# A change to a kernel

A Trainium2 kernel in raw Bass. Each change is traced through the code before it is run; then its result is given, and at the end why.

## The inputs

From the reference program:

~~~python
D_MODEL = 1024
BATCH = 1
SEQ = 512
DEPTH = 1
HEAD_DIM = 64
GROUP_WIDTH = D_MODEL // 4
MIX_WIDTH = 4 * GROUP_WIDTH
N_GROUP_HEADS = GROUP_WIDTH // HEAD_DIM
SHORT_CONV_K = 3
DSWA_CONFIGS = ((128, 1), (512, 4), (2048, 16))
POOL_WINDOWS = (2, 4, 8, 16)
POOL_GROUP = GROUP_WIDTH // len(POOL_WINDOWS)
ROPE_THETA = 500000.0
ROPE_DIM = HEAD_DIM // 4
Q_BLOCK = 128
MEM_LEN = 256
XA_HEADS = 4
XA_HEAD_DIM = D_MODEL // XA_HEADS
D_FF = ((8 * D_MODEL // 3 + 127) // 128) * 128
FFN_CONV_K = 3
RMS_EPS = 1e-6
NEG_INF = -1e30
FORGET_BIAS_INIT = 3.0
N_IN = 3 * GROUP_WIDTH + 3 * GROUP_WIDTH + 3 * GROUP_WIDTH + N_GROUP_HEADS + GROUP_WIDTH
DEPTH_2 = 2
N_A = DEPTH_2 // 2
N_B = DEPTH_2 - N_A
CHUNK = 128
D_GATE = D_MODEL
N_GROUPS = 8
GROUP_DIM = D_GATE // N_GROUPS
N_HEADS = 8
V_DIM = 2 * HEAD_DIM
QK_WIDTH = N_HEADS * 2 * HEAD_DIM
V_WIDTH = N_HEADS * V_DIM
D_FF_2 = int(math.ceil(8 * D_MODEL / 3 / 256) * 256)
EPS = 1e-6
_drawn_inputs = setup_inputs
def setup_inputs(seed=0):
    out = dict(first_inputs(seed))
    for name, value in second_inputs(seed + 1).items():
        if name != "x":
            out[name + "_2"] = value
    return out
def setup_inputs(seed=0):
    import zlib
    import numpy as np
    out = dict(_drawn_inputs(seed))
    spreads = {}
    factors = {'b_forget': 64.0,
     'pool_scale': 5.366,
     'g_xa': 8.0,
     'g_mem': 8.0,
     'g_ffn': 3.279,
     'b_norm_2': 3.349,
     'b_lambda_2': 5.808,
     'b_subln_2': 3.457}
    for name, (base, spread) in spreads.items():
        noise = np.random.default_rng([zlib.crc32(name.encode()), seed]).standard_normal(out[name].shape)
        drawn = base * np.exp(spread * noise) if base else spread * noise
        out[name] = __import__('jax').numpy.asarray(drawn.astype(out[name].dtype))
    for name, factor in factors.items():
        out[name] = (out[name] * factor).astype(out[name].dtype)
    return out
~~~

## The kernel

This version passes the check below. Parts that the changes do not touch are left out, as marked.

~~~python
import math
from contextlib import ExitStack
import numpy as np
import concourse.bass as bass
from concourse import mybir
F32 = mybir.dt.float32
F32R = mybir.dt.float32r
I32 = mybir.dt.int32
ALU = mybir.AluOpType
ACT = mybir.ActivationFunctionType
AX = mybir.AxisListType
P = 128
D = 1024
S = 512
# ... lines 15 to 17 left out
TB = S // P
# ... lines 19 to 21 left out
G = D // 4
# ... lines 23 to 26 left out
N_DIFF = 8
# ... lines 28 to 38 left out
EARLY_PANELS = 3
XA_ITEMS = XA_HEADS * TB
XQ_FIRST = 3
# ... lines 42 to 47 left out
UNITS = (("w_in", 2 * KC + 5), ("w_out_early", LAST), ("mem_k", KC), ("mem_v", KC), ("w_out", LAST), ("xq", KC), ("xo_early", LAST), ("xo", LAST),
         ("up", 2 * FC), ("down", FC), ("a_v", KC), ("a_u", KC), ("a_out", KC), ("gu0", 2 * FC), ("down0", FC),
         ("kv_v", KC), ("qk", 2 * KC), ("bo_early", LAST), ("bo", LAST), ("gu1", 2 * FC), ("down1", FC))
# ... lines 51 to 57 left out
    if MOVED[0] <= u < MOVED[1]:
        return u + MOVED[2] - MOVED[1]
    return u - LAST if MOVED[1] <= u < MOVED[2] else u
PARAMS = (("g_mix", KC), ("g_xa", KC), ("g_mem", KC), ("g_ffn", KC), ("a_norm", KC), ("ffn_norm0", KC),
          ("kv_norm", KC), ("b_norm", KC), ("ffn_norm1", KC), ("g_first", KC), ("a_gain", KC), ("g_final", KC), ("a_v_norm", KC),
          ("b_forget", 1), ("w_sconv", 3 * GC), ("pool_scale", GC), ("w_ffconv", 3 * 2 * FC), ("b_subln", 1),
          ("eps", 1), ("inv_freq", 1), ("inv_window", GC), ("slopes", N_DIFF))
AT = {}
N_PARAMS = 0
for _name, _n in PARAMS:
    AT[_name] = N_PARAMS
    N_PARAMS += _n
CONSTS = (("ident", P), ("ones", P), ("rope_perm", P), ("causal", P), ("keep", P), ("inv_count", GC * 16),
          ("pick", 2 * N_DIFF - 1))
CAT = {}
N_CONSTS = 0
for _name, _n in CONSTS:
    CAT[_name] = N_CONSTS
    N_CONSTS += _n
TWO_PI = 2.0 * math.pi
TURN_1 = 201.0 / 32.0
TURN_2 = round((TWO_PI - TURN_1) * 2.0 ** 17) / 2.0 ** 17
TURN_3 = round((TWO_PI - TURN_1 - TURN_2) * 2.0 ** 27) / 2.0 ** 27
TURN_4 = TWO_PI - TURN_1 - TURN_2 - TURN_3
ROUNDER = 1.5 * 2.0 ** 23
PI_BELOW = 3.1415925
def bass_two_blocks(nc, weights, x_cols, mem_cols, positions, params, consts, dil_table, head_rows, alibi_table, head_picks,
                    pool_blocks, spatial, spatial_bias, lambdas, out):
    ctx = ExitStack()
    def sem(name):
        return ctx.enter_context(nc.semaphore(name))
    def stage(name, *signals):
        return {s: sem(f"{name}_{s}") for s in signals}
    def at(const, i=None, per=0):
        return const if i is None else const + i * per
    def diff_items(step, depth):
        for n in range(4 * N_DIFF + depth):
            step(n)
# ... lines 96 to 102 stand in the diff
        x = sb("x", [P, KC, S])
        xg_hi = sb("xg_hi", [P, KC, S], F32R)
        xg_lo = sb("xg_lo", [P, KC, S], F32R)
        w_raw = sb("w_raw", [P, 2, D])
        w_hi = sb("w_hi", [P, 2, D], F32R)
        w_lo = sb("w_lo", [P, 2, D], F32R)
        par = sb("par", [P, N_PARAMS])
        r_rows = sb("r_rows", [P, TB])
        rms_rows = sb("rms_rows", [P, TB])
        lam_dot = sb("lam_dot", [P, 2])
        lam_exp = sb("lam_exp", [P, 2])
        lam = sb("lam", [P, 1])
        subln = sb("subln", [P, 1])
        sb("con_to_line", [P, LINE // 4])
        con = sb("con", [P, N_CONSTS])
        sb("r_to_line", [P, LINE // 2])
        r_cols = sb("r_cols", [P, S])
        squares = sb("squares", [P, 2, S])
        square_sum = sb("square_sum", [P, S])
        lam_in = sb("lam_in", [P, 4 * HD])
        s_ctx = ExitStack()
        mix = dict(hi=sb("mix_hi", [P, KC, S], F32R, s_ctx), lo=sb("mix_lo", [P, KC, S], F32R, s_ctx))
        kv_ctx = ExitStack()
        xa = dict(hi=mix["hi"], lo=mix["lo"], k=sb("xa_k", [P, KC, M], F32, kv_ctx), v=sb("xa_v", [P, MB, D], F32, kv_ctx))
        kv_ctx.close()
        rope = dict(
            pos=sb("pos", [P, S], I32, s_ctx), ang=sb("ang", [P, S], F32, s_ctx),
            turns=sb("turns", [P, S], F32, s_ctx), red=sb("red", [P, S], F32, s_ctx),
            cos=sb("cos", [P, S], F32, s_ctx), sin=sb("sin", [P, S], F32, s_ctx),
            prod=sb("rope_prod", [P, S], F32, s_ctx), heads=sb("heads", [P, N_FORGET * P], F32, s_ctx))
        m_ctx = ExitStack()
        mix.update(
            proj=sb("proj", [P, 17, S], F32, m_ctx), v=sb("mix_v", [P, TB, 2 * G], F32, m_ctx),
            dil=sb("dil", [P, BAND], F32, m_ctx),
            c_rows=sb("c_rows", [P, S], F32, m_ctx), nci=sb("nci", [P, TB, N_FORGET], F32, m_ctx))
        memory = dict(
            sq=sb("mem_sq", [P, 2, M], F32, m_ctx), acc=sb("mem_acc", [P, M], F32, m_ctx),
            diagonal=sb("mem_diagonal", [P, M], F32, m_ctx), rms_rows=sb("mem_rms_rows", [P, MB], F32, m_ctx),
# ... lines 141 to 185 left out
        xa.update(q=sb("xa_q", [P, KC, S], F32, c_ctx))
# ... lines 187 to 190 left out
        ffn = dict(
            hi=sb("hid_hi", [P, FC, S], F32R, f_ctx), lo=sb("hid_lo", [P, FC, S], F32R, f_ctx),
            ua=sb("up_a", [P, S + 2], F32, f_ctx), ug=sb("up_g", [P, S + 2], F32, f_ctx),
            ta=sb("conv_a", [P, S], F32, f_ctx), tg=sb("conv_g", [P, S], F32, f_ctx),
            gate=sb("gate", [P, S], F32, f_ctx), h=sb("hid", [P, S], F32, f_ctx))
        f_ctx.close()
        g_ctx = ExitStack()
        sg = dict(
            hi=sb("sg_hi", [P, KC, S], F32R, g_ctx), lo=sb("sg_lo", [P, KC, S], F32R, g_ctx),
            u=sb("sg_u", [P, KC, S], F32, g_ctx), v=sb("sg_v", [P, TB, D], F32, g_ctx),
            v_hi=sb("sg_v_hi", [P, TB, D], F32R, g_ctx), v_lo=sb("sg_v_lo", [P, TB, D], F32R, g_ctx),
            v_sum=sb("sg_v_sum", [P, TB, 2], F32, g_ctx), mean=sb("sg_mean", [P, TB], F32, g_ctx),
            v_sq=sb("sg_v_sq", [P, TB], F32, g_ctx), std=sb("sg_std", [P, TB], F32, g_ctx),
            r=sb("sg_r", [P, TB], F32, g_ctx), to_line=sb("sg_to_line", [P, 3 * LINE // 4], F32, g_ctx), z=sb("sg_z", [P, S], F32, g_ctx),
            w=sb("sp_w", [P, N_SPATIAL * P], F32, g_ctx), w_hi=sb("sp_w_hi", [P, N_SPATIAL * P], F32R, g_ctx),
            w_lo=sb("sp_w_lo", [P, N_SPATIAL * P], F32R, g_ctx), b=sb("sp_b", [P, N_SPATIAL, P], F32, g_ctx))
        first = dict(
            r=sb("first_r", [P, S], F32, g_ctx), r_rows=sb("first_r_rows", [P, TB], F32, g_ctx),
            sums=sb("first_sums", [P, S], F32, g_ctx), sums_rows=sb("first_sums_rows", [P, TB], F32, g_ctx))
        g_ctx.close()
        d_ctx = ExitStack()
        da = dict(v=sb("da_v", [P, TB, D], F32, d_ctx))
        late_ctx = ExitStack()
        da["late"] = sb("da_late", [P, KC, S], F32R, late_ctx)
        late_ctx.close()
        da.update(
            o=sb("da_o", [P, KC, S], F32, d_ctx),
            xb_hi=sb("xb_hi", [P, KC, S], F32R, d_ctx), xb_lo=sb("xb_lo", [P, KC, S], F32R, d_ctx),
            alibi=sb("alibi", [P, BAND], F32, d_ctx), bias=sb("da_bias", [P, 2, BAND], F32, d_ctx),
            k=squares[:, 0, :], q=squares[:, 1, :])
        at3 = attention_buffers("at3", d_ctx, S, S, S, 2 * DIFF_SLOTS, S, S)
        da["zero"] = sb("da_zero", [P, 1], F32, d_ctx)
        at3["second"] = sb("at3_second", [P, 2 * DIFF_SLOTS], F32, d_ctx)
        def turned_pair(h, pair):
            if pair:
                halves = (at3["pt_hi"][:].rearrange("p a n -> p (a n)"), at3["pt_lo"][:].rearrange("p a n -> p (a n)"))
            elif h < N_DIFF - 1:
                halves = (da["late"][:, N_DIFF - 2, :], da["late"][:, N_DIFF - 1, :])
# ... lines 229 to 235 stand in the diff
        def token_rows(g):
            return xg_hi[0:4, 1 + g, :], xg_lo[0:4, 1 + g, :]
        head_picks_r = xg_hi[0:4, 0, :]
        head_r = lam_in
        d_ctx.close()
        o_ctx = ExitStack()
        result = sb("result", [P, KC, S], F32, o_ctx)
        o_ctx.close()
        ps = ctx.enter_context(nc.psum_tensor("ps", [P, 8, S], F32))
        ident = con[:, CAT["ident"]:CAT["ident"] + P]
        ones = con[:, CAT["ones"]:CAT["ones"] + P]
        causal = con[:, CAT["causal"]:CAT["causal"] + P]
        def column(name, c=0, rows=slice(0, P)):
            return par[rows, bass.ds(AT[name] + c, 1)]
        loads = stage("loaded", "input", "second", "rest", "con", "early", "tables", "mem", "spatial", "alibi")
        N_EARLY, N_TABLES = 2, 3
        w_loaded = [sem("weights_loaded_0"), sem("weights_loaded_1")]
        w_hi_ready = sem("weights_hi_ready")
        w_ready = sem("weights_ready")
        used = sem("units_used")
        x_ready = sem("x_ready")
        xg_hi_ready = sem("xg_hi_ready")
        xg_ready = sem("xg_ready")
        sq_ready = sem("squares_ready")
        summed = sem("squares_summed")
        sums_ready = sem("square_sums_ready")
        rms_ready = sem("rms_ready")
        r_ready = sem("r_ready")
        rows_sums_ready = sem("row_square_sums_ready")
        rows_rms_ready = sem("row_rms_ready")
        rows_ready = sem("r_rows_ready")
        w_in = stage("w_in", "evacuated", "v_ready")
        gate = stage("gate", "steps", "abs", "exp", "c", "turned", "rows")
        rot = stage("rope", "steps", "trig", "swapped", "prod", "prod_cos", "done")
        small = stage("mixer", "steps", "conv", "pooled", "product", "hi")
        mix_ready = sem("mix_ready")
        a1 = stage("at1", "staged_hi", "staged", "v_staged", "scores", "least", "exps", "inv", "probs", "turned", "pt_hi", "pt",
                   "pv", "out_hi", "bias", "bias_steps")
        a2 = stage("at2", "staged_hi", "staged", "v_staged", "scores", "least", "exps", "inv", "probs", "turned", "pt_hi", "pt",
                   "pv", "out_hi", "out")
        a3 = stage("at3", "staged_hi", "staged", "v_staged", "scores", "least", "exps", "inv", "second", "weighed", "probs",
                   "turned", "pt_hi", "pt", "pv", "out", "bias", "sq", "summed", "rms", "spread", "normed", "out_hi",
                   "out_lo")
        lams = stage("lambda", "dots", "exps", "done")
        mem = stage("mem", "hi", "lo", "sq", "summed", "sums", "rms", "r", "k_ready", "values", "v_ready")
# ... lines 281 to 284 left out
        a_in = stage("a_in", "scaled", "u", "v", "steps", "v_sq", "std", "normed", "v_hi", "v_lo",
                     "w", "w_hi", "w_lo", "first", "z_done", "z", "product", "hi", "ready")
        kv = stage("kv", "v", "qk", "xb_hi", "xb", "zero")
# ... lines 288 to 294 left out
        NORM = {"mix": 0, "xa": 1, "ffn": 2, "first": 3, "a": 4, "ffn0": 5, "kv": 6, "ffn1": 7, "final": 8}
        SPLIT = {"mix": 0, "xa": 1, "ffn": 2, "first": 3, "ffn0": 4, "kv": 5, "ffn1": 6}
# ... lines 297 to 300 left out
        ROWS = {"mix": 0, "first": 1, "a": 2, "kv": 3}
# ... lines 302 to 356 left out
        def _(pe):
# ... lines 358 to 530 left out
            def weigh(t):
                b, h = t % 8 // 2, t % 2
                pe.wait_ge(a1["pt"], t + 1)
                if t == 1:
                    pe.wait_ge(mem["rms"], 2)
# ... lines 536 to 729 left out
                    spatial_group(2 * (p - SPATIAL_FROM))
                    spatial_group(2 * (p - SPATIAL_FROM) + 1)
            into_residual("a_out", KC, 0, sg["hi"], sg["lo"], a_in["ready"], lambda k: k + 1,
                          {0: (a_in["v"], 8), 2: (a_in["scaled"], KC), 4: (a_in["z"], N_SPATIAL - 3), 5: (a_in["z"], N_SPATIAL - 2),
                           6: (a_in["z"], N_SPATIAL - 1), 7: (a_in["z"], N_SPATIAL)})
            st = ffn_stages["gu"]
            hidden("gu0", "ffn0", st, 0)
            into_residual("down0", FC, 2, ffn["hi"], ffn["lo"], st["hid"], lambda k: k + 1,
                          {0: (r_ready, NORM["ffn0"] + 1), 6: (st["scaled"], 2 * FC - 1), 7: (st["scaled"], 2 * FC)})
            u0 = FIRST["kv_v"]
            for u in range(u0, u0 + 4):
                pe.wait_ge(xg_ready, KC * SPLIT["kv"] + max(4, 2 * (u - u0 + 1)))
                values(u0, u, xg_hi, xg_lo, TB, (2, 3, 4, 5), 2)
                if u == u0 + 1:
                    pe.wait_ge(xg_ready, KC * SPLIT["kv"] + 6)
                    square_sums("kv", 6, 7)
            pe.wait_ge(r_ready, NORM["kv"] + 1)
            pe.wait_ge(rows_ready, ROWS["kv"] + 1)
            pe.wait_ge(x_ready, KC * NORM["kv"])
            for u in range(u0 + 4, u0 + KC):
                values(u0 + 4, u, xg_hi, xg_lo, TB, (6, 7, 0, 1), 2)
            qk0 = FIRST["qk"]
            def half_panel(u, to, hi, lo, half):
                if half == 0:
                    pe.wait_ge(w_ready, u + 1)
                for k in range(KC // 2 * half, KC // 2 * (half + 1)):
                    wh, wl = tile(u % 2, k)
                    mm = product(to, wh, wl, hi[:, k, :], lo[:, k, :], k == 0, k == KC - 1)
                if half:
                    mm.then_inc(used, 1)
            def qk_input(p):
                return (da["xb_hi"], da["xb_lo"]) if p % 2 else (xg_hi, xg_lo)
            pe.wait_ge(kv["v"], 4)
            for p in range(EARLY_PANELS):
                if p == 1:
                    pe.wait_ge(kv["xb"], KC)
                for half in range(2):
                    half_panel(qk0 + p, ps[:, 2 + p, :], *qk_input(p), half)
# ... lines 768 to 779 stand in the diff
                mm.then_inc(a3["spread"], 1)
            def head_spread(h, bank):
                g = h // 4
                if h % 4 == 0:
                    pe.wait_ge(a3["rms"], 4 * g + 5)
                hi, lo = token_rows(g)
                pick = head_picks_r[:, h % 4 * P:(h % 4 + 1) * P]
                nc.tensor.matmul(ps[:, bank, :], pick, hi, start=True, stop=False)
                nc.tensor.matmul(ps[:, bank, :], pick, lo, start=False, stop=True).then_inc(a3["spread"], 1)
# ... lines 789 to 797 stand in the diff
                def scores(n):
                    s, b = n // TB, n % TB
                    if b == 0:
                        pe.wait_ge(a3["staged"], 2 * (s + 1))
                    if n:
                        pe.wait_ge(a3["least"], 2 * n)
                    w = P * (b + 1)
                    qh, ql, kh, kl = (at3[f"{p}{s % 2}"] for p in ("qhi", "qlo", "khi", "klo"))
                    block_ = slice(b * P, (b + 1) * P)
                    for k, (q_, k_) in enumerate(((qh, kh), (qh, kl), (ql, kh))):
                        for h in range(2):
                            rows = slice(HD * h, HD * h + HD)
                            mm = nc.tensor.matmul(ps[:, h, 0:w], q_[rows, block_], k_[rows, 0:w],
                                                  start=k == 0, stop=k == 2)
                            if k == 2:
                                mm.then_inc(a3["scores"], 1)
                def turn(n):
                    b = n % TB
                    pe.wait_ge(a3["probs"], n + 1)
                    if n >= 2:
                        pe.wait_ge(a3["pt"], n - 1)
                    for j in range(b + 1):
                        mm = nc.tensor.transpose(ps[:, 4 + n % 2, j * P:(j + 1) * P],
                                                 at3["e"][:, 2 * (n % DIFF_SLOTS), j * P:(j + 1) * P], ident)
                    mm.then_inc(a3["turned"], 1)
                def weigh(n):
                    s, pair = n // TB, n % TB // 2
                    pe.wait_ge(a3["pt"], n + 1)
                    if pair == 0:
                        pe.wait_ge(a3["v_staged"], s + 1)
                        pe.wait_ge(a3["out"], s + 1)
                    vh, vl = at3[f"vhi{s % 2}"], at3[f"vlo{s % 2}"]
                    hi, lo = turned_pair(s, pair)
                    last = 2 * pair + 1
                    for j in range(last + 1):
                        cols = slice(j * P, (j + 1) * P)
                        one = j == last
                        mm = product(ps[:, 6, (2 * pair + one) * P:2 * (pair + 1) * P].rearrange("p (b n) -> p b n", n=P), vh[:, cols], vl[:, cols],
                                     hi[:, j, one:, :], lo[:, j, one:, :], j == 0, j == last)
                    mm.then_inc(a3["pv"], 1)
                if live(n - 4):
# ... lines 839 to 867 stand in the diff
            head_sums(N_DIFF - 1)
            output_column(5)
            heads_turned(1, 0)
            output_column(6)
            for h, bank in ((4, 1), (5, 2), (6, 0), (7, 1)):
                if h == 7:
                    pe.wait_ge(a3["normed"], 5)
                head_spread(h, bank)
            output_column(7)
            into_residual("bo", KC, 4, da["xb_hi"], da["xb_lo"], a3["out_lo"], lambda k: k + 1,
                          {0: (a3["pt"], 4 * N_DIFF), 2: (a3["out"], N_DIFF + 1), 3: (early["added"], ADDED["bo_early"] + KC - 1),
                           4: (a3["normed"], N_DIFF), 7: (early["added"], ADDED["bo_early"] + KC)}, LAST)
            st = ffn_stages["gu"]
            hidden("gu1", "ffn1", st, 4)
            into_residual("down1", FC, 6, ffn["hi"], ffn["lo"], st["hid"], lambda k: FC + k + 1,
                          {0: (r_ready, NORM["ffn1"] + 1), 6: (st["scaled"], 4 * FC - 1), 7: (st["scaled"], 4 * FC)})
            pe.wait_ge(x_ready, KC * (NORM["final"] - 1) + TB)
            for c in range(0, KC, 2):
                pe.wait_ge(finals["pairs"], c // 2 + 1)
                for b in range(TB):
                    mm = nc.tensor.matmul(ps[:, FINAL_BANKS[b], 0:1], final["squares"][:, c, b * P:(b + 1) * P], ones[:, 0:1],
                                          start=c == 0, stop=c == KC - 2)
            mm.then_inc(sums_ready, 1)
            pe.wait_ge(x_ready, KC * NORM["final"])
            for b in range(TB):
                pe.wait_ge(finals["diagonal"], b + 1)
                mm = nc.tensor.matmul(ps[:, 2, b * P:(b + 1) * P], ones, final["diagonal"][:, b * P:(b + 1) * P],
                                      start=True, stop=True)
            mm.then_inc(finals["spread"], 1)
        @block.scalar
        def _(act):
            def split(u, i=None):
                if u >= N_UNITS:
                    return
                act.wait_ge(w_loaded[u % 2], at(16 * (u // 2 + 1), i, 16))
                if u >= 2:
                    act.wait_ge(used, at(u - 1, i, 2))
                nc.scalar.activation(w_hi[:, u % 2, :], w_raw[:, u % 2, :], ACT.Copy).then_inc(w_hi_ready, 1)
# ... lines 906 to 1061 left out
            def memory_out(t):
                if t == 1:
                    act.wait_ge(mem["sums"], 1)
                    nc.scalar.activation(memory["rms_rows"][:], ps[:, 5, M:M + MB], ACT.Sqrt, bias=column("eps"),
                                         scale=1.0 / D).then_inc(mem["rms"], 1)
                if t == 2:
                    act.wait_ge(mem["sums"], 2)
                    nc.scalar.activation(memory["r_cols"][:], ps[:, 5, 0:M], ACT.Copy).then_inc(mem["rms"], 1)
# ... lines 1070 to 1225 left out
            def v_hi(b):
                act.wait_ge(a_in["normed"], b + 1)
# ... lines 1228 to 1270 left out
            into_residual("down0", FC, "kv", "kv_norm")
# ... lines 1272 to 1275 left out
            norm_rms("kv", 6, 7)
            for h in range(2):
                for u in range(u0 + 4 * h + 2 * (h == 0), u0 + 4 * h + 4):
                    split(u + 2)
                    if h:
                        for c in range(2 * (u - u0 - 4), 2 * (u - u0 - 4) + 2):
                            nc.scalar.activation(da["xb_hi"][:, c, :], x[:, c, :], ACT.Copy,
                                                 scale=column("b_norm", c)).then_inc(kv["xb_hi"], 1)
                act.wait_ge(used, u0 + 4 * h + 4)
                act.wait_ge(rows_ready, ROWS["kv"] + 1)
                for b in range(TB):
                    bank = ((2, 3, 4, 5), (6, 7, 0, 1))[h][b]
                    nc.scalar.activation(da["v"][:, b, h * S:(h + 1) * S], ps[:, bank, :], ACT.Copy,
                                         scale=r_rows[:, b:b + 1]).then_inc(kv["v"], 1)
            qk0 = FIRST["qk"]
            for p in range(EARLY_PANELS):
                split(qk0 + p + 2)
            def diff_item(n):
                def hi(n):
                    act.wait_ge(a3["turned"], n + 1)
                    s, b = n // TB, n % TB
                    if s:
                        act.wait_ge(a3["pv"], 2 * s + b // 2 - 1)
                    w = P * (b + 1)
                    nc.scalar.activation(turned_pair(s, b // 2)[0][:, 0:b + 1, b % 2, :],
                                         ps[:, 4 + n % 2, 0:w].rearrange("p (j n) -> p j n", n=P), ACT.Copy).then_inc(a3["pt_hi"], 1)
                def exp(n):
                    w = P * (n % TB + 1)
                    for h in range(2):
                        k = 2 * (n % DIFF_SLOTS) + h
                        act.wait_ge(a3["least"], 2 * n + h + 1)
                        nc.scalar.activation(at3["e"][:, k, 0:w], at3["e"][:, k, 0:w], ACT.Exp, scale=-1.0,
                                             bias=at3["least"][:, k:k + 1], accum_out=at3["sums"][:, k:k + 1]).then_inc(a3["exps"], 1)
                def second(n):
                    act.wait_ge(a3["second"], n + 1)
                    w = P * (n % TB + 1)
                    k = 2 * (n % DIFF_SLOTS) + 1
                    nc.scalar.activation(at3["e"][:, k, 0:w], at3["e"][:, k, 0:w], ACT.Copy,
                                         scale=at3["second"][:, k:k + 1]).then_inc(a3["weighed"], 1)
                def output(h):
                    act.wait_ge(a3["pv"], 2 * (h + 1))
                    nc.scalar.activation(da["o"][:, h, :], ps[:, 6, :], ACT.Copy).then_inc(a3["out"], 1)
                if live(n - 5):
                    hi(n - 5)
                if n % TB == 2 and live(n - 7):
                    output(n // TB - 2)
                if live(n - 1):
                    exp(n - 1)
# ... lines 1324 to 1349 stand in the diff
                        split(FIRST["bo_early"] + 2 + f)
            def head_square(h):
                act.wait_ge(a3["v_staged"], 1 + h % 2)
                act.wait_ge(a3["out"], h + 2)
                if h >= 2:
                    act.wait_ge(a3["summed"], h - 1)
                nc.scalar.activation(head_squares(h), da["o"][:, h, :].rearrange("p (b t) -> p b t", b=TB),
                                     ACT.Square).then_inc(a3["sq"], 1)
            def heads_rms(g):
                act.wait_ge(a3["summed"], 4 * (g + 1))
                nc.scalar.activation(head_r[:, 16 * g:16 * g + 16], ps[:, 2, 16 * g:16 * g + 16], ACT.Sqrt, bias=column("eps"),
                                     scale=1.0 / P).then_inc(a3["rms"], 1)
            def heads_hi(g):
                act.wait_ge(a3["spread"], 5 * g + 1)
                nc.scalar.activation(token_rows(g)[0], ps[0:4, 3 if g == 0 else 0, :], ACT.Copy).then_inc(a3["rms"], 1)
            def head_hi(h):
                act.wait_ge(a3["normed"], h + 1)
                nc.scalar.activation(da["xb_hi"][:, h, :], da["o"][:, h, :], ACT.Copy).then_inc(a3["out_hi"], 1)
            act.sem_inc(a3["out"], 1)
            diff_items(diff_item, 7)
            head_square(N_DIFF - 1)
            heads_rms(1)
            split(FIRST["bo"])
            heads_hi(1)
            for h in range(4, N_DIFF):
                head_hi(h)
            split(FIRST["bo"] + 1)
            into_residual("bo", LAST, "ffn1", "ffn_norm1")
            swiglu("gu1", "ffn1", 4)
            into_residual("down1", FC, "final", None)
            norm_rms("final")
        @block.vector
        def _(dve):
            def split(u, i=None):
                if u >= N_UNITS:
                    return
                dve.wait_ge(w_hi_ready, at(u + 1, i, 2))
                nc.vector.tensor_tensor(w_lo[:, u % 2, :], w_raw[:, u % 2, :], w_hi[:, u % 2, :].bitcast(F32),
                                        ALU.subtract).then_inc(w_ready, 1)
# ... lines 1389 to 1605 left out
            def memory_out(t):
                if t == 1:
                    dve.wait_ge(mem["rms"], 1)
# ... lines 1609 to 1613 left out
                if t == 2:
                    dve.wait_ge(mem["rms"], 2)
# ... lines 1616 to 1703 left out
            for t in range(XA_ITEMS + 6):
                panel_out = t % 2 == 0 and 0 < t <= 2 * (KC - XQ_FIRST)
                if panel_out:
# ... lines 1707 to 1722 left out
                if panel_out:
# ... lines 1724 to 1818 left out
            def normed(b):
                nc.vector.tensor_scalar(sg["v"][:, b, :], sg["v"][:, b, :], sg["mean"][:, b:b + 1], sg["r"][:, b:b + 1], ALU.add,
                                        ALU.mult).then_inc(a_in["normed"], 1)
# ... lines 1822 to 1846 left out
            normed(0)
            split(u0 + 3)
            normed(1)
            v_lo(0)
            for p in range(2, KC):
                panel_scaled(p)
                if p < TB:
                    normed(p)
# ... lines 1855 to 1894 left out
            into_residual("down0", FC, "kv", "kv_norm", 2)
            nc.vector.memset(da["zero"][:], 0.0).then_inc(kv["zero"], 1)
# ... lines 1897 to 1899 left out
            norm_r("kv", True)
            for u in range(u0 + 2, u0 + KC):
                split(u + 2)
                for c in range(2 * (u - u0 - 4), 2 * (u - u0 - 4) + 2):
                    if c >= 0:
                        dve.wait_ge(kv["xb_hi"], c + 1)
                        nc.vector.scalar_tensor_tensor(out=da["xb_lo"][:, c, :], in0=x[:, c, :], scalar=column("b_norm", c),
                                                       in1=da["xb_hi"][:, c, :].bitcast(F32), op0=ALU.mult,
                                                       op1=ALU.subtract).then_inc(kv["xb"], 1)
            qk0 = FIRST["qk"]
            def panel_out(p, bank):
                dve.wait_ge(used, qk0 + p + 1)
                if p >= 2:
                    dve.wait_ge(a3["staged"], p - 1)
                if p % 2:
                    nc.vector.scalar_tensor_tensor(out=da["q"], in0=ps[:, bank, :], scalar=-HD ** -0.5, in1=r_cols[:],
                                                   op0=ALU.mult, op1=ALU.mult).then_inc(kv["qk"], 1)
                else:
                    scaled(da["k"], bank, kv["qk"])
            for p in range(EARLY_PANELS):
                panel_out(p, 2 + p)
                split(qk0 + p + 2)
            dve.wait_ge(lams["done"], 1)
            def diff_item(n):
                def least(n):
                    s, b = n // TB, n % TB
                    w = P * (b + 1)
                    if n >= DIFF_SLOTS:
                        dve.wait_ge(a3["turned"], n + 1 - DIFF_SLOTS)
                    if b == 0:
                        dve.wait_ge(a3["bias"], s + 1)
                    if n == 0:
                        dve.wait_ge(loads["alibi"], 16)
                    for h in range(2):
                        k = 2 * (n % DIFF_SLOTS) + h
                        dve.wait_ge(a3["scores"], 2 * n + h + 1)
                        nc.vector.tensor_tensor_reduce(at3["e"][:, k, 0:w], ps[:, h, 0:w],
                                                       da["bias"][:, s % 2, S - P - b * P:S - P - b * P + w], 1.0, FAR,
                                                       ALU.add, ALU.min, at3["least"][:, k:k + 1]).then_inc(a3["least"], 1)
                def inverse(n):
                    k = 2 * (n % DIFF_SLOTS)
                    dve.wait_ge(a3["exps"], 2 * n + 2)
                    nc.vector.reciprocal(at3["inv"][:, k:k + 2], at3["sums"][:, k:k + 2]).then_inc(a3["inv"], 1)
                    dve.wait_ge(a3["inv"], n + 1)
                    nc.vector.tensor_scalar(at3["second"][:, k + 1:k + 2], at3["inv"][:, k + 1:k + 2], lam[:, 0:1], None,
                                            ALU.mult).then_inc(a3["second"], 1)
                def probs(n):
                    w = P * (n % TB + 1)
                    k = 2 * (n % DIFF_SLOTS)
                    dve.wait_ge(a3["weighed"], n + 1)
                    nc.vector.scalar_tensor_tensor(out=at3["e"][:, k, 0:w], in0=at3["e"][:, k, 0:w],
                                                   scalar=at3["inv"][:, k:k + 1], in1=at3["e"][:, k + 1, 0:w], op0=ALU.mult,
                                                   op1=ALU.subtract).then_inc(a3["probs"], 1)
                def lo(n):
                    w = P * (n % TB + 1)
                    dve.wait_ge(a3["pt_hi"], n + 1)
                    b = n % TB
                    hi, lo = (half[:, 0:b + 1, b % 2, :] for half in turned_pair(n // TB, b // 2))
# ... lines 1958 to 1964 stand in the diff
                    inverse(n - 2)
                if live(n):
                    least(n)
# ... lines 1968 to 1989 stand in the diff
                for f in (0, 1):
# ... lines 1991 to 2002 stand in the diff
                nc.vector.scalar_tensor_tensor(out=da["o"][:, h, :], in0=da["o"][:, h, :], scalar=subln[:, 0:1],
                                               in1=ps[:, bank, :], op0=ALU.mult, op1=ALU.mult).then_inc(a3["normed"], 1)
            def head_lo(h):
                dve.wait_ge(a3["out_hi"], h + 1)
                nc.vector.tensor_tensor(da["xb_lo"][:, h, :], da["o"][:, h, :], da["xb_hi"][:, h, :].bitcast(F32),
                                        ALU.subtract).then_inc(a3["out_lo"], 1)
            def output_column(j):
                early_sum("bo_early", j, 3 if j % 2 else 7)
            diff_items(diff_item, 5)
            output_column(4)
            heads_inverse(1)
            output_column(5)
            heads_lo(1)
            split(FIRST["bo"])
            output_column(6)
            head_normed(4, 1)
            head_normed(5, 2)
            head_lo(4)
            head_normed(6, 0)
            head_lo(5)
            head_normed(7, 1)
            head_lo(6)
            output_column(7)
            head_lo(7)
            split(FIRST["bo"] + 1)
            dve.wait_ge(early["added"], ADDED["bo_early"] + KC)
            into_residual("bo", LAST, "ffn1", "ffn_norm1", 4)
            swiglu("gu1", "ffn1", 4)
            into_residual("down1", FC, "final", None, 6)
            dve.wait_ge(rms_ready, NORM["final"] + TB // 2)
            nc.vector.reciprocal(r_rows[:], rms_rows[:]).then_inc(finals["r_rows"], 1)
            dve.wait_ge(finals["r_rows"], 1)
            for b in range(TB):
                nc.vector.tensor_scalar(final["diagonal"][:, b * P:(b + 1) * P], ident, r_rows[:, b:b + 1], None,
                                        ALU.mult).then_inc(finals["diagonal"], 1)
            dve.wait_ge(finals["spread"], 1)
            for c in range(KC):
# ... lines 2040 to 2042 left out
        def _(pool):
# ... lines 2044 to 2119 left out
            for norm in ("ffn", "first", "ffn0", "kv"):
# ... lines 2121 to 2124 left out
            pool.wait_ge(kv["zero"], 1)
            pool.wait_ge(kv["v"], 8)
            def parts_of(set_, n_split, c, *parts):
                for k, (name, src) in enumerate(parts):
# ... lines 2129 to 2133 left out
                    pool.wait_ge(kv["zero"], 1)
# ... lines 2135 to 2137 left out
            def stage_qk(s, c):
# ... lines 2139 to 2141 left out
                for k, name in enumerate(("k", "q")):
# ... lines 2143 to 2147 left out
                    pool.wait_ge(kv["qk"], at(2 * s + k + 1, c, 4))
# ... lines 2149 to 2158 left out
            with pool.Fori(1, N_DIFF // 2) as c:
# ... lines 2160 to 2162 left out
            stage_v(1, None, N_DIFF - 2, 3 * N_DIFF - 1)
# ... lines 2164 to 2184 left out
def _constants():
# ... lines 2186 to 2204 left out
    con[:, CAT["pick"] + N_DIFF - 1] = 1.0
# ... lines 2206 to 2213 left out
    picks = np.zeros((N_DIFF, N_DIFF, P), np.float32)
    for h in range(N_DIFF):
        picks[h, h, :] = 1.0
    return con, dil, alibi, heads.reshape(P, -1), picks.reshape(N_DIFF, -1)
def _lay_out(i):
# ... lines 2219 to 2225 left out
    qk = [w_in[:, g3:g3 + 2 * G], w_in[:, 2 * g3:2 * g3 + 2 * G]]
    panels = np.concatenate([gate] + conv + [w_in[:, gate0 + N_FORGET:]] + qk, 1)
# ... lines 2228 to 2230 left out
    up, xkv, kv, a_in = a["w_up"][0], a["w_xkv"][0], a["kv_w_2"], a["a_w_in_2"][0]
    gu, dn = a["ffn_w_gu_2"], a["ffn_w_down_2"]
    stream = [_tiles(panels), *_halves(values), _tiles(xkv[:, :D]), *_halves(xkv[:, D:]), _rows(w_out, 1),
# ... lines 2234 to 2236 left out
              *_halves(kv[:, D:]), _pairs(kv[:, :D], a["b_w_q_2"][0]), _rows(a["b_w_o_2"][0], 1),
# ... lines 2238 to 2257 left out
    par[:, AT["slopes"]:AT["slopes"] + N_DIFF] = 2.0 ** (-8.0 * (np.arange(N_DIFF) + 1) / N_DIFF)
# ... lines 2259 to 2284 left out
~~~

## The check

Each version is built for the chip and then run in the instruction-level simulator with its race detector on. The run must end, and the outputs must be finite and agree with the reference within bounds. A version can fail by a data race, a semaphore race, a deadlock, NaN or inf, wrong values, a read of memory that it has not written, or a refusal by the build. The simulator fills memory that was never written with NaN and refuses most reads of bytes that still belong to an earlier tile.

## Change 1, to the kernel above

~~~diff
--- before.py
+++ after.py
@@ -96,7 +96,7 @@
     def live(n):
         return 0 <= n < 4 * N_DIFF
     def panel_due(n):
-        return n % 2 == 0 and 0 < n <= 2 * (2 * N_DIFF - EARLY_PANELS)
+        return n % 2 == 1 and 1 < n <= 2 * (2 * N_DIFF - EARLY_PANELS) + 1
     with ctx:
         def sb(name, shape, dt=F32, where=ctx):
             return where.enter_context(nc.sbuf_tensor(name, shape, dt))
@@ -229,7 +229,7 @@
             else:
                 halves = (xg_hi[:, KC - 1, :], xg_lo[:, KC - 1, :])
             return [half.rearrange("p (j b n) -> p j b n", b=2, n=P) for half in halves]
-        BO_EARLY = 4 * N_DIFF - 2
+        BO_EARLY = 4 * N_DIFF - 3
         COLUMN_ITEMS = (BO_EARLY, BO_EARLY + 1, BO_EARLY + 3, BO_EARLY + 5)
         def head_squares(h):
             return da["v"][:, :, P * (h % 2):P * (h % 2) + P]
@@ -768,12 +768,14 @@
             pe.wait_ge(kv["v"], 8)
             def head_sums(h):
                 pe.wait_ge(a3["sq"], h + 1)
+                if h == 4:
+                    pe.wait_ge(a3["normed"], 3)
                 for b in range(TB):
                     i = 16 * (h // 4) + TB * b + h % 4
                     mm = nc.tensor.matmul(ps[:, 2, i:i + 1], head_squares(h)[:, b, :], ones[:, 0:1], start=True, stop=True)
                 mm.then_inc(a3["summed"], 1)
             def heads_turned(g, bank):
-                pe.wait_ge(a3["rms"], 4 * g + 3)
+                pe.wait_ge(a3["rms"], 5 * g + 2)
                 for b in range(TB):
                     i = 32 + 16 * g + TB * b
                     mm = nc.tensor.matmul(ps[0:4, bank, b * P:(b + 1) * P], head_r[:, i:i + 4], ident, start=True, stop=True)
@@ -789,9 +791,8 @@
             def output_column(j):
                 if j == 0:
                     pe.wait_ge(a3["out_lo"], 4)
-                if j < 2:
-                    pe.wait_ge(a3["normed"], 3 + j)
-                else:
+                    pe.wait_ge(kv["qk"], 2 * N_DIFF)
+                if j >= 2:
                     pe.wait_ge(early["added"], ADDED["bo_early"] + j - 1)
                 early_column("bo_early", j, 3 if j % 2 else 7, da["xb_hi"], da["xb_lo"])
             def diff_item(n):
@@ -839,29 +840,29 @@
                     turn(n - 4)
                 if live(n):
                     scores(n)
-                if n >= 12 and n % TB == 0 and n // TB - 3 < N_DIFF - 1:
+                if n >= 12 and n % TB == 0 and n // TB - 3 < N_DIFF - 1 and n // TB - 3 != 3:
                     head_sums(n // TB - 3)
-                if n == 25:
-                    heads_turned(0, 3)
-                if n == 26:
-                    pe.wait_ge(kv["qk"], 2 * N_DIFF)
-                    head_spread(0, 7)
-                if n == 27:
-                    head_spread(1, 3)
-                    pe.wait_ge(a3["normed"], 1)
-                    head_spread(2, 7)
-                if n == 28:
-                    pe.wait_ge(a3["normed"], 2)
-                    head_spread(3, 3)
-                p = EARLY_PANELS + n // 2
-                if p < 2 * N_DIFF:
-                    if n % 2 == 0 and n:
+                p = EARLY_PANELS + (n - 1) // 2
+                if n and p < 2 * N_DIFF:
+                    if n % 2 and n > 1:
                         pe.wait_ge(kv["qk"], p)
-                    half_panel(qk0 + p, ps[:, 7, :], *qk_input(p), n % 2)
+                    half_panel(qk0 + p, ps[:, 7, :], *qk_input(p), (n - 1) % 2)
                 if n in COLUMN_ITEMS:
                     output_column(COLUMN_ITEMS.index(n))
                 if live(n - 6) and n % 2:
                     weigh(n - 6)
+                if n == 23:
+                    head_sums(3)
+                if n == 24:
+                    heads_turned(0, 3)
+                if n == 25:
+                    head_spread(0, 2)
+                    head_spread(1, 3)
+                if n == 26:
+                    pe.wait_ge(a3["normed"], 1)
+                    head_spread(2, 2)
+                    pe.wait_ge(a3["normed"], 2)
+                    head_spread(3, 3)
             diff_items(diff_item, 6)
             pe.wait_ge(a3["least"], 8 * N_DIFF)
             output_column(4)
@@ -1324,26 +1325,23 @@
                 if live(n - 2):
                     second(n - 2)
                 if panel_due(n):
-                    split(qk0 + EARLY_PANELS - 1 + n // 2 + 2)
+                    split(qk0 + EARLY_PANELS - 1 + (n - 1) // 2 + 2)
                 if n == 8:
                     act.wait_ge(r_ready, NORM["kv"] + 1)
                     act.dma_start(square_sum[0:4, :], head_picks[0:4, 0:4 * P]).then_inc(loads["alibi"], 16)
-                if n >= 11 and n % TB == 3:
+                if n >= 11 and n % TB == 3 and n // TB - 2 != 3 or n == 22:
                     head_square(n // TB - 2)
+                if n == 23:
+                    heads_rms(0)
                 if n == 24:
-                    act.wait_ge(kv["qk"], 2 * N_DIFF - 1)
+                    heads_hi(0)
                     act.wait_ge(loads["alibi"], 2 * 16)
                     nc.scalar.activation(head_picks_r, square_sum[0:4, :], ACT.Copy).then_inc(a3["rms"], 1)
-                    heads_rms(0)
-                if n == 25:
-                    heads_hi(0)
                 if n == 27:
                     act.wait_ge(kv["qk"], 2 * N_DIFF)
-                    head_hi(0)
+                    for h in range(3):
+                        head_hi(h)
                 if n == 28:
-                    head_hi(1)
-                    head_hi(2)
-                if n == 29:
                     head_hi(3)
                 for f in (0, 1):
                     if n == COLUMN_ITEMS[2 * f + 1] + 1:
@@ -1958,7 +1956,7 @@
                     nc.vector.tensor_tensor(lo, ps[:, 4 + n % 2, 0:w].rearrange("p (j n) -> p j n", n=P),
                                             hi.bitcast(F32), ALU.subtract).then_inc(a3["pt"], 1)
                 if panel_due(n):
-                    panel_out(EARLY_PANELS - 1 + n // 2, 7)
+                    panel_out(EARLY_PANELS - 1 + (n - 1) // 2, 7)
                 if live(n - 5):
                     lo(n - 5)
                 if live(n - 2):
@@ -1968,22 +1966,21 @@
                 if live(n - 3):
                     probs(n - 3)
                 if panel_due(n):
-                    split(qk0 + EARLY_PANELS - 1 + n // 2 + 2)
+                    split(qk0 + EARLY_PANELS - 1 + (n - 1) // 2 + 2)
                 if n == 24:
                     heads_inverse(0)
                 if n == 25:
                     heads_lo(0)
                 if n == 26:
-                    head_normed(0, 7)
+                    head_normed(0, 2)
+                    head_normed(1, 3)
                 if n == 27:
-                    head_normed(1, 3)
-                    head_normed(2, 7)
+                    head_normed(2, 2)
+                    head_normed(3, 3)
                     head_lo(0)
+                    head_lo(1)
                 if n == 28:
-                    head_normed(3, 3)
-                    head_lo(1)
                     head_lo(2)
-                if n == 29:
                     head_lo(3)
                 if n - 1 in COLUMN_ITEMS:
                     output_column(COLUMN_ITEMS.index(n - 1))
@@ -1991,12 +1988,12 @@
                     if n == COLUMN_ITEMS[2 * f + 1] + 1:
                         split(FIRST["bo_early"] + 2 + f)
             def heads_inverse(g):
-                dve.wait_ge(a3["rms"], 4 * g + 2)
+                dve.wait_ge(a3["rms"], 5 * g + 1)
                 i = 16 * g
                 nc.vector.reciprocal(head_r[:, 32 + i:48 + i], head_r[:, i:i + 16]).then_inc(a3["rms"], 1)
             def heads_lo(g):
                 hi, lo = token_rows(g)
-                dve.wait_ge(a3["rms"], 4 * g + 4)
+                dve.wait_ge(a3["rms"], 5 * g + 3)
                 nc.vector.tensor_tensor(lo, ps[0:4, 3 if g == 0 else 0, :], hi.bitcast(F32), ALU.subtract).then_inc(a3["rms"], 1)
             def head_normed(h, bank):
                 dve.wait_ge(a3["spread"], 5 * (h // 4) + h % 4 + 2)
~~~

### Trace

1. Hunks in the diff's order.
- `panel_due`: even n in 2..26 becomes odd n in 3..27.
- `BO_EARLY`: 30 becomes 29, so `COLUMN_ITEMS` is (29, 30, 32, 34).
- PE `head_sums`: h == 4 gains a wait on `a3["normed"]` 3. `heads_turned` waits `a3["rms"]` 5g+2.
- PE `output_column`: `normed` waits for j < 2 go; j == 0 waits `kv["qk"]` 16.
- PE `diff_item`: `head_sums(3)` moves to the end of n = 23, panel halves shift one item, and the group-0 spreads use banks 2 and 3 at n = 25, 26.
- ACT: `head_square(3)` at 22, `heads_rms(0)` at 23, `heads_hi(0)` then the picks copy at 24 without the `kv["qk"]` 15 wait, `head_hi` at 27 and 28.
- DVE: panel index shift, `head_normed`/`head_lo` moves, `rms` thresholds 5g+1 and 5g+3.

2. Panels. PE has `p = EARLY_PANELS + (n - 1) // 2`: n = 1, 2 give p = 3 halves 0, 1; n = 13, 14 give p = 9; n = 25, 26 give p = 15. DVE evacuates `EARLY_PANELS - 1 + (n - 1) // 2`: n = 3 gives 3, n = 15 gives 9, n = 27 gives 15. That is 13 panels on both sides, each evacuated one item after its second half. PE at n = 3 waits `kv["qk"]` 4, which `panel_out(3)` supplies at the start of DVE item 3, needing `used` from PE item 2. At n = 1 there is no such wait; bank 7 was covered by `pe.wait_ge(kv["v"], 8)`.

3. Is staging now too late for the scores? Head s needs panel 2s+1, out at DVE n = 4s-1; `scores(4s)` waits `staged` 2(s+1). For s = 1 this is item 3 against item 4; for s = 7, item 27 against 28. Pool's own staging lines are partly left out, but their printed dependency is `kv["qk"]`. V staging of s is first needed by `weigh(4s+1)` at PE n = 4s+7, so the one-item delay still precedes it.

4. Weights. The split at n = 3 is unit qk0+5; ACT waits `used` qk0+4, reached by panel 3 at PE n = 2. At n = 27 it is qk0+17, the second `bo_early` unit, waiting `used` qk0+16, reached at PE n = 26. Unit qk0+16 is split at n = 25, before column 0 at n = 29. The later splits fall at n = 31 and 35, each one item after columns 1 and 3. The body of `early_column` is left out, but columns 0 to 3, their sums and the later splits all shift together.

5. Moved `head_square(3)`. Precedence of `and` over `or` gives n = 22 and excludes 23; 22 // 4 - 2 = 3. It waits `a3["out"]` 5. `output(3)` runs earlier in the same ACT item and makes 5 with the initial `sem_inc`. Its `pv` 8 comes from `weigh(15)` at PE n = 21. The buffer wait `summed` 2 was met at PE n = 16. `head_sums(3)` on PE 23 follows `sq` 4. The order 0, 1, 2, 3, then 4 at n = 28 is kept.

6. Could the new placement close a cycle? ACT 23 stops in `heads_rms(0)` until PE reaches the end of 23, but `exp(22)` and `second(21)` are already issued. PE 23 needs `probs(19)`, `least(22)`, `lo(17)` from DVE 22, `panel_out(13)` from the head of DVE 23, and `out` 5 from ACT 22. `heads_inverse(0)` on DVE 24 needs `rms` 1 and `scores(24)`, issued before `heads_turned`. ACT 24 issues `hi(19)` and `exp(23)` before `heads_hi(0)` waits for PE. No cycle there.

7. Items 25 to 28. PE 25 waits `rms` 5 after `scores(25)`; DVE 25 reaches `heads_lo(0)` needing that score, `hi(20)` and `exp(23)`. PE 26 waits `normed` 1 and 2 after `scores(26)`; DVE 26 performs both normalizations, needing spreads 2 and 3 from PE 25. DVE 27 normalizes 2 and 3 before `head_lo(0)`. ACT 27 takes `kv["qk"]` 16 from the first act of DVE 27, then `head_hi(0..2)` on `normed` 1..3. DVE 28's `head_lo(3)` needs ACT 28's `head_hi(3)`, which needs `normed` 4 from DVE 27. All resolve.

8. The `rms` count. Values: `heads_rms(0)` 1, inverse 2, `heads_hi` 3, then picks (ACT) and `heads_lo` (DVE), totalling 5. Can DVE's wait for 3 pass without `heads_hi`? Picks follows `heads_hi` on ACT, and the Trainium skill's PSUM page gives ScalarE a strict FIFO queue, so 3 always includes `heads_hi`. `4 * g + 5` = 5 needs both picks and `heads_lo`, so neither can stand in for the other. The sixth increment, `heads_rms(1)`, waits `summed` 8, behind the spreads on PE. For g = 1 the thresholds are 6, 7, 8, 9, equal to the old ones. A detector that objects to the shared `rms` count remains a small risk.

9. Removed `kv["qk"]` 15 wait. `head_picks_r` and `token_rows(0)` overlay chunks 0 and 1 of `xg_hi`/`xg_lo`, read last by even panel 14. Its second half is at PE n = 24, before `heads_turned(0, 3)` in the same item. The skill's tensor engine page says matmuls start and complete in program order, so `spread` 1, which `heads_hi(0)` waits on, follows those reads. The picks copy comes later on ACT, and `heads_lo` follows through `rms` 3. Closed.

10. Bank 2. `head_spread(0, 2)` overwrites the sums that `heads_rms(0)` read; `rms` 5 covers the read. `head_spread(2, 2)` waits `normed` 1. `head_sums(4)` at n = 28 writes columns 16 onward of bank 2 while `head_normed(2, 2)` might still read: `pe.wait_ge(a3["normed"], 3)` closes it. `head_normed(2, 2)` reads the whole bank, those columns included, so that wait is required and present.

11. Bank 3. `heads_turned` output is read by `heads_hi` and `heads_lo`, both inside `rms` 5, before `head_spread(1, 3)`. `head_spread(3, 3)` waits `normed` 2. Column 1 writes bank 3 without its old `normed` 4 wait. Column 0 waited `out_lo` 4, whose `head_lo(3)` waited `out_hi` 4, whose `head_hi(3)` waited `normed` 4; PE order carries it to column 1.

12. Bank 7 and `xb`. Column 0 overwrites bank 7 after `kv["qk"]` 16, hence after `panel_out(15)`. `head_hi` overwrites `xb_hi`, the input of panel 15, after that same 16; `head_lo` follows `out_hi`. Columns 2 and 3 wait `added`, supplied by DVE 30 and 31 ahead of PE 32 and 34.

13. No new buffers, shapes or operand kinds appear, and every re-read value has its earlier writer. The riskiest new access is `head_sums(4)` in bank 2 after the spreads, closed by the `normed` 3 wait; next is the shared `rms` count, closed by needing all five. The forecast is that the version passes.

Verdict before the run: it passes the check (chance of passing: 82 in 100).

### Result

The version passed the check. It also gave the right result on a Trainium2 chip.

## Why change 1 passed

A near version failed with a data race:

~~~text
PsumBankConflict: PSUM bank conflict (core 0): PE WRITE(ps) and the earlier DVE READ(ps) both use PSUM bank 2, partitions 0-31, and nothing orders them: the earlier instruction is DVE instruction #1302 and engine PE is only synchronized with DVE instructions through #1300.
[cut]
~~~

From that version to this one:

~~~diff
--- before.py
+++ after.py
@@ -769,4 +769,6 @@
             def head_sums(h):
                 pe.wait_ge(a3["sq"], h + 1)
+                if h == 4:
+                    pe.wait_ge(a3["normed"], 3)
                 for b in range(TB):
                     i = 16 * (h // 4) + TB * b + h % 4
~~~

The schedule could most easily have broken in PSUM bank 2. The change makes `head_spread(2, 2)` write that bank at PE n = 26, and `head_normed(2, 2)` read it at DVE item 27. At PE n = 28 `head_sums(4)` writes columns 16, 20, 24 and 28 of the same bank. The read covers the whole bank, these columns included, and the Trainium skill's PSUM page makes the unit of conflict the bank and 32-partition quadrant.

The line that keeps it right is `if h == 4: pe.wait_ge(a3["normed"], 3)`, which orders the third normalization before the new sums. The near version differs only by lacking it, and its message is a DVE read and a PE write of bank 2 with nothing between.

The message does not name the lines, but the ids fit. Without that wait, the latest DVE instruction PE has waited on by then is likely `probs(24)`, through `pe.wait_ge(a3["probs"], n + 1)` in `turn(24)`. In DVE item 27 `probs` is followed by one `split` and then `head_normed(2, 2)`, which agrees with #1300 and #1302. The `sq` wait concerns ACT's squares, and of DVE's instructions `scores(28)` waits directly only on the earlier `least(27)`.

The PE wait on `normed` 2 at n = 26 covers only heads 0 and 1.

The trace in hindsight. The forecast was right. Step 10 decided it: it named `head_normed(2, 2)` against `head_sums(4)` in bank 2 and the `normed` 3 wait, and the near version's message confirms that the wait is needed. Step 8's open doubt, about the shared `rms` count, is settled for the checker: the version passed with the race detector on. Steps 3 and 4 rested partly on left-out staging and `early_column` lines, as they said. Step 12's supply of `added` also rests on the unprinted `early_sum`.

To carry over. When a PSUM bank gains a new use between older ones, find for the next writer of that bank a wait that covers the last read by another engine, even where the columns differ; a wait on an earlier instruction of that engine is not enough.
